# A change to a kernel

A Trainium2 kernel in raw Bass. Each change is traced through the code before it is run; then its result is given, and at the end why.

## The inputs

From the reference program:

~~~python
D_MODEL = 1024
BATCH = 1
SEQ = 512
DEPTH = 2
DEC_BATCH = 8
DEC_SEQ = 16
PAST_LEN = 512
CHUNK = 64
D_MIX = D_MODEL
H_A = 8
HEAD_DIM = 64
N_KV = 2
GROUP = H_A // N_KV
H_IDX = 8
D_IDX = 64
TOPK_MAX = 256
Q_BLOCK = 128
NUM_BUCKETS = 32
MAX_DISTANCE = 128
H_B = 4
DK_B = 64
DV_B = 64
C_CONV = 256
CONV_W = 31
D_FF = 2816
EPS = 1e-6
WIDTH_A = H_A * HEAD_DIM
WIDTH_B = H_B * DV_B
WIDTH_C = C_CONV
SPLIT_SIZES = (H_A * HEAD_DIM, N_KV * HEAD_DIM, N_KV * HEAD_DIM, H_IDX * D_IDX, D_IDX, H_IDX,
               H_B * DK_B, H_B * DK_B, H_B * DV_B, H_B * DV_B, 2 * C_CONV)
D_IN = sum(SPLIT_SIZES)
SPLIT_POINTS = tuple(int(v) for v in np.cumsum(SPLIT_SIZES)[:-1])
kernel_name = "hybrid_stream_dsa_hgrn2_conv_step"
_drawn_inputs = setup_inputs
def setup_inputs(seed: int = 0) -> dict:
    key = jax.random.key(seed)
    ks = jax.random.split(key, 32)
    f32 = jnp.float32
    nrm = lambda k, shape, scale: jax.random.normal(k, shape, f32) * scale
    gain = lambda k, shape: 1.0 + 0.05 * jax.random.normal(k, shape, f32)
    return {
        "x_prompt": nrm(ks[0], (BATCH, SEQ, D_MODEL), 1.0),
        "x_sample": nrm(ks[1], (DEC_BATCH, DEC_SEQ, D_MODEL), 1.0),
        "cache_attn_k": nrm(ks[2], (DEPTH, DEC_BATCH, PAST_LEN, N_KV, HEAD_DIM), 1.0),
        "cache_attn_v": nrm(ks[3], (DEPTH, DEC_BATCH, PAST_LEN, N_KV, HEAD_DIM), 1.0),
        "cache_idx_k": nrm(ks[4], (DEPTH, DEC_BATCH, PAST_LEN, D_IDX), 1.0),
        "state_hgrn": nrm(ks[5], (DEPTH, DEC_BATCH, H_B, DK_B, DV_B), 0.5),
        "state_conv": nrm(ks[6], (DEPTH, DEC_BATCH, CONV_W - 1, C_CONV), 0.5),
        "norm_ffn1": gain(ks[7], (DEPTH, 2, D_MODEL)),
        "ffn1_w_gate_up": nrm(ks[8], (DEPTH, D_MODEL, 2 * D_FF), D_MODEL ** -0.5),
        "ffn1_w_down": nrm(ks[9], (DEPTH, D_FF, D_MODEL), D_FF ** -0.5),
        "norm_mix": gain(ks[10], (DEPTH, 2, D_MODEL)),
        "w_in": nrm(ks[11], (DEPTH, D_MODEL, D_IN), D_MODEL ** -0.5),
        "w_out": nrm(ks[12], (DEPTH, D_MIX, D_MODEL), D_MIX ** -0.5),
        "rel_bias": nrm(ks[13], (NUM_BUCKETS, H_A), 0.5),
        "hgrn_lb_logits": nrm(ks[14], (DEPTH, H_B * DK_B), 1.0),
        "hgrn_gnorm": gain(ks[15], (DEPTH, DV_B)),
        "conv_w": nrm(ks[16], (DEPTH, CONV_W, C_CONV), CONV_W ** -0.5),
        "conv_b": nrm(ks[17], (DEPTH, C_CONV), 0.02),
        "conv_ln_g": gain(ks[18], (DEPTH, C_CONV)),
        "conv_ln_b": nrm(ks[19], (DEPTH, C_CONV), 0.02),
        "norm_ffn2": gain(ks[20], (DEPTH, 2, D_MODEL)),
        "ffn2_w_gate_up": nrm(ks[21], (DEPTH, D_MODEL, 2 * D_FF), D_MODEL ** -0.5),
        "ffn2_w_down": nrm(ks[22], (DEPTH, D_FF, D_MODEL), D_FF ** -0.5),
    }
def setup_inputs(seed=0):
    import zlib
    import numpy as np
    out = dict(_drawn_inputs(seed))
    spreads = {}
    factors = {'conv_ln_b': 2.763}
    for name, (base, spread) in spreads.items():
        noise = np.random.default_rng([zlib.crc32(name.encode()), seed]).standard_normal(out[name].shape)
        drawn = base * np.exp(spread * noise) if base else spread * noise
        out[name] = __import__('jax').numpy.asarray(drawn.astype(out[name].dtype))
    for name, factor in factors.items():
        out[name] = (out[name] * factor).astype(out[name].dtype)
    return out
~~~

## The kernel

This version passes the check below. Parts that the changes do not touch are left out, as marked.

~~~python
from contextlib import ExitStack
import concourse.bass as bass
from concourse import mybir
F32 = mybir.dt.float32
F32R = mybir.dt.float32r
I32 = mybir.dt.int32
ALU = mybir.AluOpType
ACT = mybir.ActivationFunctionType
DEPTH, D, DFF = 2, 1024, 2816
SEQ, NS, LS, PAST = 512, 8, 16, 512
TOK = SEQ + NS * LS
KD = D // 128
# ... lines 13 to 18 left out
QI, KI, KA, VA, IB, QA, QB, FB, GB, CA, CG, SPARE = 0, 4, 5, 6, 7, 9, 13, 15, 17, 19, 21, 23
# ... lines 20 to 22 left out
TOPK_P, TOPK_S = SEQ // 4, (PAST + LS) // 4
# ... lines 24 to 29 left out
NREL = 656
P_FFN1, P_PREV, P_MIX, P_MIXED, P_FFN2, P_FFN1D = 0, 8, 16, 24, 32, 40
P_TAP, P_CB, P_LNG, P_LNB, P_GN = 48, 48 + 2 * TAPS, 50 + 2 * TAPS, 52 + 2 * TAPS, 54 + 2 * TAPS
# ... lines 33 to 39 left out
LEAD_BANK = 3
# ... lines 41 to 46 left out
        self.streams = name == "b"
        self.np = 128 * sum(t < 4 for t in tiles)
class Block:
    def __init__(self, kind, b, tile, c, nk, at, first=False, last=False):
        self.kind, self.b, self.tile, self.c, self.nk, self.at = kind, b, tile, c, nk, at
        self.first, self.last = first, last
class Stage:
    def __init__(self, kind, layer, group, half=0):
        self.kind, self.layer, self.group, self.half = kind, layer, group, half
        self.blocks, self.lead, self.ys = [], None, None
EARLY, LATE = range(0, 12), range(12, 15)
def build(nc, ins, outs):
    stack = ExitStack()
    with stack:
        def sb(name, shape, dt=F32):
            return stack.enter_context(nc.sbuf_tensor(name, shape, dt))
        sems, totals = {}, {}
        def sem(name):
            if name not in sems:
                sems[name] = stack.enter_context(nc.semaphore(name))
            return sems[name]
# ... lines 68 to 71 left out
            def at(self, n):
                return self.sem, self.base + n
# ... lines 74 to 79 left out
        A = Group("a", 384, 0, (0, 1, 2))
# ... lines 81 to 94 left out
        stage = sb("stage", [128, 2, WTILE])
        wr = sb("wr", [128, 3, 2, WBLOCK], F32R)
        sg = sb("sg", [128, 2, A.n])
        sq_x = sb("sq_x", [128, 2, A.n])
        sq_y = sb("sq_y", [128, A.n])
        ssum_x = sb("ssum_x", [128, A.n])
# ... lines 101 to 109 stand in the diff
        lb_all = sb("lb_all", [128, DEPTH, 4])
        SHARED = 3840
        shared = sb("shared", [128, SHARED])
        for g in groups:
            g.rs_tok = sb(f"rs_tok_{g.name}", [128, g.nt])
            g.y_tok = sb(f"y_tok_{g.name}", [128, g.nt])
        ps = stack.enter_context(nc.psum_tensor("ps", [128, 8, 512], F32))
# ... lines 117 to 132 left out
                names = "abcd"[:len(shape)]
                return v.rearrange(f"p ({' '.join(names)}) -> p {' '.join(names)}", **dict(zip(names, shape)))
# ... lines 135 to 148 stand in the diff
        HREL = NREL // 2
        w_in = [sem(f"w_in{j}") for j in range(2)]
# ... lines 151 to 176 left out
        def run(st, start=0, end=None):
            nonlocal n_hid
            mine = []
# ... lines 180 to 210 left out
        for source, _, _, _, n in tiles:
# ... lines 212 to 221 left out
        def load_tile(sp, n):
            for at, size, src in tiles[n][0]:
                sp.dma_start(stage[:, n % 2, at:at + size], src).then_inc(w_in[n % 2], 16)
        def load_behind(sp, n):
            _, b0, count, _, tile = tiles[n]
# ... lines 227 to 229 left out
        def split_hi(act, n):
            if n < n_blocks:
                b = blocks[n]
                act.wait_ge(w_in[b.tile % 2], landed[b.tile])
                act.activation(split_of(b, 0), raw_of(b), ACT.Copy).then_inc(w_hi, 1)
        def split_lo(dve, n):
            if n < n_blocks:
                b = blocks[n]
                dve.wait_ge(w_hi, n + 1)
                dve.tensor_tensor(split_of(b, 1), raw_of(b), split_of(b, 0).bitcast(F32), ALU.subtract).then_inc(w_lo, 1)
# ... lines 240 to 244 left out
        class Lead:
# ... lines 246 to 296 left out
            def act(self, act, tick):
                g = self.g
                k = tick - 3
                if tick == 0 and self.ys:
                    act.wait_ge(*(self.y_step.at(2) if self.folded else self.y_total.at(1)))
                    src = g.y_tok[:] if self.folded else ps[:, LEAD_BANK, 0:g.nt]
                    act.activation(g.y_tok[:], src, ACT.Sqrt, bias=EPS / self.factor ** 2,
                                   scale=1.0 / (D * self.factor ** 2)).then_inc(self.y_root.sem, 1)
                elif 0 <= k < KD and self.pre is not None:
                    act.wait_ge(*self.x_ready.at(k + 1))
                    act.activation(g.hr[:, 0, k], g.x[:, k], ACT.Identity,
                                   scale=self.gain(self.pre, k)).then_inc(self.hi.sem, 1)
                    if k >= 3:
                        act.wait_ge(*self.summed.at(k - 2))
                    dst = ssum_x[:, 0:g.n] if k == 0 else sq_x[:, k % 2, 0:g.n]
                    act.activation(dst, g.x[:, k], ACT.Square).then_inc(self.squared.sem, 1)
                elif tick == 12 and self.pre is not None:
                    act.wait_ge(*self.total.at(1))
                    act.activation(g.rs_tok[:], ps[:, LEAD_BANK, 0:g.nt], ACT.Sqrt, bias=EPS,
                                   scale=1.0 / D).then_inc(self.root.sem, 1)
# ... lines 317 to 332 left out
            def dve(self, dve, tick):
# ... lines 334 to 348 left out
                elif 0 <= k <= KD:
                    if k < KD:
                        if self.ys:
                            if k + 1 < KD:
                                self.scale_y(dve, k + 1)
# ... lines 354 to 360 stand in the diff
                        dve.scalar_tensor_tensor(out=g.hr[:, 1, k - 1], in0=g.x[:, k - 1],
                                                 scalar=self.gain(self.pre, k - 1),
                                                 in1=g.hr[:, 0, k - 1].bitcast(F32), op0=ALU.mult,
                                                 op1=ALU.subtract).then_inc(self.split.sem, 1)
                elif tick == 13 and self.pre is not None:
                    dve.wait_ge(*self.root.at(1))
                    dve.reciprocal(g.rs_tok[:], g.rs_tok[:]).then_inc(self.rec.sem, 1)
        class MixLead:
# ... lines 369 to 377 left out
            def act(self, act, tick):
# ... lines 379 to 383 left out
                for k in MIX_ORDER[3 * tick:3 * tick + 3]:
                    act.activation(g.hr[:, 0, k], g.proj[:, MIX_SLOT[k]], ACT.Copy).then_inc(self.hi.sem, 1)
# ... lines 386 to 393 left out
        def keys_of(t):
            return 128 * (t + 1)
        class Mixer:
            def __init__(self, l, group, lead, p0, prev):
                self.l, self.g, self.lead, self.p0, self.prev = l, group, lead, p0, prev
                g, n, s = group, group.n, group.streams
                self.streams = s
# ... lines 401 to 413 stand in the diff
                self.copies = len(self.prompt) + s
                self.kt_at = 384 if s else 0
                pg = g.proj
                self.pg = pg
                self.qp, self.kp, self.gate, self.f = (pg[:, c:c + 2] for c in (QB, FB, GB, IB))
                self.yc, self.sqc = pg[:, CA:CA + 2], pg[:, CG:CG + 2]
# ... lines 420 to 460 left out
                else:
# ... lines 462 to 466 left out
                    self.pt = pg[:, KA:KA + 2]
                self.nbm = 3 if s else 4
                np_, nu, nl = len(self.prompt), self.nu, self.nl
# ... lines 470 to 476 stand in the diff
                self.ic_in = [Signal(f"sel_ic_in{j}", 16 * s) for j in range(NS)]
# ... lines 478 to 522 left out
            def cols(self, t):
                c = 128 * t - self.kt_at
                return slice(c, c + 128)
# ... lines 526 to 535 left out
            def keys(self, u):
                kind, t, _ = self.units[u]
                return keys_of(t) if kind == "p" else LALL
            def out_bank(self, u):
                kind, t, _ = self.units[u]
# ... lines 541 to 558 left out
            def sp(self, sp, T):
# ... lines 560 to 577 left out
                if u is not None and self.units[u][0] == "p":
# ... lines 579 to 587 left out
                    table = ins["table"]
# ... lines 589 to 596 left out
            def sp_streams(self, sp, T):
# ... lines 598 to 621 left out
                if T == self.att - 2:
                    sp.wait_ge(*self.scored.at(self.scored_to[-1]))
                    table = ins["table"]
# ... lines 625 to 646 left out
            def values_in(self, sp, b):
                sp.dma_start(flat(self.vcb[:, b % 3]), ins["vc"][self.l, b]).then_inc(self.vc_in[b % 3].sem, 16)
            def pe(self, pe, T):
                g, pg, s = self.g, self.pg, self.streams
                if T == 3:
                    self.placed(pe, KI)
                    for i, t in enumerate(self.rows):
                        mm = pe.transpose(ps[:, 7, 128 * i:128 * i + 128], pg[:, KI, self.cols(t)], ident)
                    mm.then_inc(self.wi_mm.sem, 1)
                    if s:
                        pe.wait_ge(ident_in, 16)
                        pe.matmul(ps[:, 4, 0:128], headsel[64:72, :], pg[64:72, KI, 128:256], start=True,
                                  stop=True).then_inc(self.wi_mm.sem, 1)
# ... lines 660 to 675 stand in the diff
                    b = T - 10
                    pe.wait_ge(*self.relu_done.at(self.nl + b + 1))
                    pe.matmul(ps[:, 6, :], self.wall[:, b], self.rb[:, (self.nl + b) % 3, 0:PAST], start=(b == 0),
                              stop=(b == NS - 1))
                    pe.matmul(ps[:, 7, 0:LS], self.wall[:, b], self.rb[:, (self.nl + b) % 3, PAST:], start=(b == 0),
                              stop=(b == NS - 1)).then_inc(self.mixed.sem, 1)
                if T == 23:
                    pe.wait_ge(evac, self.p0 + NPROJ)
                    pe.wait_ge(*self.relu_done.at(self.nl + (NS if s else 0)))
# ... lines 685 to 694 left out
                if T == self.os_at:
                    pe.wait_ge(*self.h_squared.at(g.nt))
                    pe.wait_ge(*self.h_copied.at(g.nt))
# ... lines 698 to 706 stand in the diff
                if T == self.ln_at + 3:
                    pe.wait_ge(*self.csq.at(2))
                    pe.wait_ge(*self.mean_ready.at(1))
                    for gg in range(2):
                        mm = pe.matmul(ps[:, bank, 0:g.n], ones[:], self.sqc[:, gg], start=(gg == 0), stop=(gg == 1))
                    mm.then_inc(self.cvar_mm.sem, 1)
                if s and T == self.att - 1:
                    pe.wait_ge(*self.oroot.at(1))
                    for b in range(NS):
                        mm = pe.transpose(ps[0:LS, 5 + b // 4, 128 * (b % 4):128 * (b % 4) + 128],
# ... lines 717 to 724 stand in the diff
                u = self.unit_at(T, 4)
                if u is not None:
                    self.values(pe, u)
            def stream_logits(self, pe, b):
# ... lines 729 to 732 left out
                pe.wait_ge(*self.relu_done.at(self.nl + b))
                new = slice(128 + LS * b, 128 + LS * b + LS)
                new_kid = slice(SEQ + LS * b, SEQ + LS * b + LS)
# ... lines 736 to 742 stand in the diff
                g = self.g
                if i == 0:
# ... lines 745 to 752 left out
                for t in range(g.nt if LEVELS[i] <= 8 else len(self.prompt)):
                    cols = slice(128 * t, 128 * t + 128)
# ... lines 755 to 760 left out
            def o_within(self, pe, t, bank):
                for gg in range(2):
                    for r in (0, 64):
                        hd = gg + 2 * (r // 64)
# ... lines 765 to 788 left out
            def pe_states(self, pe, k):
# ... lines 790 to 809 left out
                if not s and 0 <= t < 3:
                    pe.wait_ge(*self.state.at(11))
                    bank = (7, 6, 5)[t]
# ... lines 813 to 822 left out
                if s and ph == 0 and 0 <= j < 4:
# ... lines 824 to 832 left out
                    for i in range(4):
                        b = 4 * half + i
                        at = 128 + LS * b
                        for r in (0, 64):
                            mm = pe.matmul(ps[r:r + 64, 4, 128 * gg + LS * b:128 * gg + LS * b + LS],
                                           self.s0q[r:r + 64, j % 2, i, r:r + 64], self.qp[r:r + 64, gg, at:at + LS],
                                           start=(j == 0 and i == 0), stop=False, skip_group_check=True)
# ... lines 840 to 862 stand in the diff
                    pe.matmul(ps[r:r + 64, 5, :], qs, self.bm[r:r + 64, u % 3], start=True, stop=False,
                              skip_group_check=True)
                    pe.matmul(ps[r:r + 64, 6, 0:LS], qs, self.pg[r:r + 64, KA, new], start=True, stop=False,
                              skip_group_check=True)
                pe.matmul(ps[:, 5, :], self.rowsel[:, u % 3], self.msk_s[:, 0:PAST], start=False, stop=True,
                          skip_group_check=True)
                pe.matmul(ps[:, 6, 0:LS], self.rowsel[:, u % 3], self.msk_s[:, PAST:], start=False, stop=True,
                          skip_group_check=True).then_inc(self.s_done.sem, 1)
            def turn(self, pe, u):
                kind, t, _ = self.units[u]
# ... lines 873 to 880 stand in the diff
                    mm = pe.transpose(ps[:, 7, 128 * kt:128 * kt + 128], self.pb[:, u % 3, 128 * kt:128 * kt + 128], ident)
                if kind == "s":
                    mm = pe.transpose(ps[0:LS, 3, 0:128], self.pb[:, u % 3, PAST:], ident)
                mm.then_inc(self.turned.sem, 1)
            def values(self, pe, u):
                kind, t, hd = self.units[u]
                pe.wait_ge(*self.pt_ready.at(u + 1))
                bank = self.out_bank(u)
# ... lines 889 to 901 left out
                for r in (0, 64):
# ... lines 903 to 906 left out
                    mm = pe.matmul(o, self.vnew[0:LS, b, r:r + 64], self.ptn[0:LS, u % 2, r:r + 64], start=False, stop=True)
                mm.then_inc(self.pv_done.sem, 1)
            def act(self, act, T):
                g, pg, s = self.g, self.pg, self.streams
                mine = slice(g.c0, g.c0 + g.n)
# ... lines 912 to 924 stand in the diff
                    if n >= 3:
                        act.wait_ge(*self.weighed.at(n - 2))
                    act.activation(self.rb[:, n % 3, 0:keys], ps[:, 5 + n % 3, 0:keys], ACT.Relu).then_inc(
                        self.relu_done.sem, 1)
                if s and T == 7:
                    self.placed(act, QI + 3)
                    act.activation(self.qis.rearrange("p b (h i) -> p b h i", h=4),
                                   pg[:, QI:QI + 4, 128:256].rearrange("p h (b i) -> p b h i", b=NS),
                                   ACT.Copy).then_inc(self.qis_ready.sem, 1)
                b = T - 9
                if s and 0 <= b < NS:
                    n = self.nl + b
                    act.wait_ge(*self.logits.at(n + 1))
# ... lines 938 to 941 left out
                    act.activation(self.rb[:, n % 3], flat(ps[:, 4:6])[:, 0:LALL], ACT.Relu).then_inc(self.relu_done.sem, 1)
# ... lines 943 to 946 left out
                if T == 13 and s:
                    act.activation(self.up[:, :, 0:TAPS - 1], conv_tail[:], ACT.Copy).then_inc(self.glu_ready.sem, 1)
                if T == 14 and not s:
                    act.wait_ge(*self.glu_ready.at(3))
                    act.activation(conv_tail[:], self.up[:, :, g.np:], ACT.Copy).then_inc(self.tail.sem, 1)
                for m in self.taps_at(T):
                    self.scale_tap(act, m)
                if T == 24:
# ... lines 955 to 957 left out
                    act.activation(flat(self.kp), flat(self.kp), ACT.Sigmoid, scale=-1.0).then_inc(self.sig_k.sem, 1)
# ... lines 959 to 963 left out
                if T == self.os_at:
# ... lines 965 to 971 stand in the diff
                if T == self.ln_at + 2:
# ... lines 973 to 975 left out
                if T == self.ln_at + 3:
                    act.wait_ge(*self.cvar_mm.at(1))
                    act.wait_ge(*self.kv_out.at(48))
                    act.activation(self.crs, ps[:, bank, 0:g.n], ACT.Sqrt, bias=EPS, scale=1.0 / 256).then_inc(
                        self.croot.sem, 1)
                if T == self.ln_at + 7:
                    for gg in range(2):
                        act.wait_ge(*self.cnorm.at(gg + 1))
                        act.activation(self.yc[:, gg], self.yc[:, gg], ACT.Silu,
                                       bias=par[:, self.l, P_LNB + gg:P_LNB + gg + 1],
                                       scale=par[:, self.l, P_LNG + gg:P_LNG + gg + 1]).then_inc(self.conv_done.sem, 1)
# ... lines 987 to 992 left out
                if u is not None:
                    keys = self.keys(u)
                    act.wait_ge(*self.low_ready.at(u + 1))
                    act.activation(self.pb[:, u % 3, 0:keys], self.pb[:, u % 3, 0:keys], ACT.Exp, scale=-1.0,
                                   bias=self.low[:, u:u + 1], accum_out=self.norm[:, u:u + 1]).then_inc(self.exp_done.sem, 1)
                u = self.unit_at(T, 3)
                if u is not None:
                    kind = self.units[u][0]
                    keys = min(self.keys(u), PAST)
# ... lines 1002 to 1009 left out
            def scale_tap(self, act, m):
# ... lines 1011 to 1018 left out
                dst = self.product[:, n % 2] if w else self.yc[:, gg]
                tap = par[:, self.l, P_TAP + m:P_TAP + m + 1]
                bias = par[:, self.l, P_CB + gg:P_CB + gg + 1] if w == 0 else 0.0
# ... lines 1022 to 1026 left out
            def act_states(self, act, k):
                g, s, pg = self.g, self.streams, self.pg
# ... lines 1029 to 1039 left out
                if s and ph == 0 and 0 <= j < 4:
# ... lines 1041 to 1045 left out
                    for i in range(4):
                        b = 4 * half + i
                        done = act.activation(self.kstm[:, i], self.kst_of(1)[:, 128 * gg:128 * gg + 128], ACT.Copy,
                                              scale=batchmask[:, b:b + 1])
# ... lines 1050 to 1260 left out
            def keep(self, dve, i, t):
                dst = self.sc[:, t].rearrange("p (a g i) -> p a g i", a=2, g=2)
                src = self.pair_of(t).rearrange("p a (g i) -> p a g i", g=2)
# ... lines 1264 to 1330 left out
            def lowest(self, dve, u):
                kind, t, _ = self.units[u]
                keys = self.keys(u)
                dve.wait_ge(*self.s_done.at(u + 1))
                if u >= 3:
# ... lines 1336 to 1342 stand in the diff
                    src, bias = flat(ps[:, 5:7])[:, 0:keys], toeps[:]
                dve.tensor_tensor_reduce(out=self.pb[:, u % 3, 0:keys], in0=src, in1=bias, scale=-0.125, scalar=3.0e38,
                                         op0=ALU.add, op1=ALU.min,
                                         accum_out=self.low[:, u:u + 1]).then_inc(self.low_ready.sem, 1)
            def copy_out(self, dve, u):
                kind, t, hd = self.units[u]
# ... lines 1349 to 1419 left out
        def opens(st, b):
            return b is st.blocks[0] and (st.kind == P or st in (stages["f1a", 0], stages["f2b", 0], stages["f2b", 1]))
        def second(st, b):
            return b is st.blocks[1] and opens(st, st.blocks[0])
        STORED = 16 * 2 * KD
# ... lines 1425 to 1441 stand in the diff
                        ahead = b.b + 3
                        if ahead < n_blocks:
                            _, b0, count, _, n = tiles[blocks[ahead].tile]
# ... lines 1445 to 1451 left out
                    last_b.sp(sp, tick)
# ... lines 1453 to 1469 stand in the diff
                        if b.b == 0:
# ... lines 1471 to 1490 left out
                        if opens(st, b):
# ... lines 1492 to 1518 stand in the diff
                        split_hi(act, b.b + 3)
# ... lines 1520 to 1524 left out
                        elif b.kind == "u":
                            act.wait_ge(evac, b.b + 1)
                            act.activation(g.hid[:, 0, b.at], sg[:, 1, 0:g.n], ACT.Copy).then_inc(hid_hi, 1)
                        elif b.kind in "do" and b.last:
                            act.wait_ge(evac, b.b + 1)
                            d, ys = b.at, st.ys
                            if d == 1 and ys.before is not None:
                                act.wait_ge(*ys.before.lead.y_total.at(1))
                            if d >= 2:
# ... lines 1534 to 1539 stand in the diff
                        for part, tick in beside(b):
                            part.act(act, tick)
                for tick in EARLY:
                    last_b.act(act, tick)
# ... lines 1544 to 1557 stand in the diff
                        if b.b == 0:
                            for tick in EARLY:
# ... lines 1560 to 1567 left out
                            part.pool(pool, tick)
                for tick in EARLY:
# ... lines 1570 to 1583 stand in the diff
                    for b in mine:
# ... lines 1585 to 1590 stand in the diff
                            st.lead.dve(dve, 13)
                            split_lo(dve, b.b + 3)
# ... lines 1593 to 1595 left out
                        src = ps[:, b.b % 3, 0:g.n]
                        if b is st.blocks[0] and st.kind != O:
                            dve.wait_ge(*st.lead.rs_done.at(1))
                        if b.kind == "g":
                            dve.tensor_tensor(sg[:, 0, 0:g.n], src, g.rs[:], ALU.mult).then_inc(evac, 1)
# ... lines 1601 to 1603 left out
                        elif b.kind == "u":
# ... lines 1605 to 1607 left out
                            dve.tensor_tensor(sg[:, 1, 0:g.n], sg[:, 0, 0:g.n], src, ALU.mult).then_inc(evac, 1)
# ... lines 1609 to 1613 left out
                        elif b.kind == "p":
                            dve.tensor_tensor(g.proj[:, b.at], src, g.rs[:], ALU.mult).then_inc(evac, 1)
                        elif b.kind == "o" or b.first:
                            dve.tensor_copy(g.y[:, b.at], src).then_inc(evac, 1)
                        else:
                            dve.tensor_tensor(g.y[:, b.at], g.y[:, b.at], src, ALU.add).then_inc(evac, 1)
                        for part, tick in beside(b):
                            part.dve(dve, tick)
# ... lines 1622 to 1628 stand in the diff
                            dve.tensor_tensor(t_lbe[:, 6:8], l1, t_lbm[:, 0:2], ALU.subtract).then_inc(lb_step, 1)
                        if b.b == 10:
                            dve.wait_ge(lb_step, 4)
                            dve.tensor_tensor(t_lbm[:, 0:2], l0, l1, ALU.add).then_inc(lb_step, 1)
                            dve.wait_ge(lb_step, 5)
                            dve.reciprocal(t_lbm[:, 2:4], t_lbm[:, 0:2]).then_inc(lb_step, 1)
                            dve.wait_ge(lb_step, 6)
                            dve.tensor_tensor(t_lbe[:, 4:6], l0, t_lbm[:, 2:4], ALU.mult).then_inc(lb_step, 1)
                            dve.tensor_tensor(t_lbe[:, 6:8], l1, t_lbm[:, 2:4], ALU.mult).then_inc(lb_step, 1)
                            dve.wait_ge(lb_step, 8)
                            dve.tensor_tensor(t_lb[:, 2:4], t_lbe[:, 4:6], t_lbe[:, 6:8], ALU.add).then_inc(lb_step, 1)
                            dve.tensor_tensor(lb_all[:, 0, 0:2], t_lbe[:, 4:6], t_lbe[:, 4:6],
                                              ALU.subtract).then_inc(lb_step, 1)
                            dve.wait_ge(lb_step, 9)
                            dve.tensor_tensor(lb_all[:, 1, 0:2], t_lb[:, 2:4], t_lbe[:, 4:6],
                                              ALU.subtract).then_inc(lb_step, 1)
                            dve.wait_ge(lb_step, 11)
# ... lines 1646 to 1649 left out
def _constants(np):
# ... lines 1651 to 1657 left out
    for hd in range(8):
        hs[64 + hd] = (head == hd) * WI_SCALE
    bm = p[:, None] // 16 == np.arange(8)[None, :]
# ... lines 1661 to 1674 left out
def kernel(**inputs):
# ... lines 1676 to 1680 left out
    consts, wsel, rowsel, levels, hot = _constants(np)
# ... lines 1682 to 1684 left out
    def pairs(w):
        l, _, n = w.shape
# ... lines 1687 to 1705 left out
    before = np.concatenate([gains[5][:1], gains[5]], 0)
# ... lines 1707 to 1711 left out
    params = np.concatenate(last[:1] + [before] + last[1:], 2)
    lb = v["hgrn_lb_logits"].reshape(DEPTH, 2, 128).transpose(2, 0, 1).reshape(128, 4)
# ... lines 1714 to 1734 left out
    args, ins, outs = {}, {}, {}
# ... lines 1736 to 1738 left out
        ins[name] = nc.dram_tensor(f"in_{name}", args[f"in_{name}"].shape, dt, kind="ExternalInput").ap()
    ins["table"] = nc.dram_tensor("bias_table", (8, 128, NREL), _mybir.dt.float32, kind="Internal").ap()
    for name, shape in shapes.items():
        outs[name] = nc.dram_tensor(f"out_{name}", shape, _mybir.dt.float32, kind="ExternalOutput").ap()
# ... lines 1743 to 1759 left out
~~~

## The check

Each version is built for the chip and then run in the instruction-level simulator with its race detector on. The run must end, and the outputs must be finite and agree with the reference within bounds. A version can fail by a data race, a semaphore race, a deadlock, NaN or inf, wrong values, a read of memory that it has not written, or a refusal by the build. The simulator fills memory that was never written with NaN and refuses most reads of bytes that still belong to an earlier tile.

## Change 1, to the kernel above

~~~diff
--- before.py
+++ after.py
@@ -101,9 +101,8 @@
         par = sb("par", [128, DEPTH + 1, NPAR])
         cst = sb("cst", [128, NCONST])
         ones = sb("ones", [128, 128])
-        kz = sb("kz", [128, 2, SEQ])
-        kiz = sb("kiz", [128, SEQ])
-        kid = sb("kid", [128, TOK])
+        kk = sb("kk", [128, TOK])
+        ka = sb("ka", [128, SEQ])
         tok_v = sb("tok_v", [128, 4, 128])
         carry = sb("carry", [128, 2, 128])
         conv_tail = sb("conv_tail", [128, 2, TAPS - 1])
@@ -135,14 +134,14 @@
         def flat(view):
             return view.rearrange("p a n -> p (a n)")
         stored = sem("stored")
-        const_in, par_in, ident_in, table_ready, table_out = (
-            sem(n) for n in ("const_in", "par_in", "ident_in", "table_ready", "table_out"))
-        lb_step, table_mm, x_in_a, x_in_b, zeroed = (
-            sem(n) for n in ("lb_step", "table_mm", "x_in_a", "x_in_b", "zeroed"))
+        par_first, const_in, par_in, ident_in, table_ready, table_out = (
+            sem(n) for n in ("par_first", "const_in", "par_in", "ident_in", "table_ready", "table_out"))
+        lb_step, table_mm, x_in_b, zeroed = (sem(n) for n in ("lb_step", "table_mm", "x_in_b", "zeroed"))
+        x_in_a = [sem(f"x_in_a{j}") for j in range(4)]
         scratch = flat(B.proj)
         t_rows = scratch[:, 0:8 * NREL].rearrange("p (h n) -> p h n", h=8)
-        t_hot = scratch[0:32, 8 * NREL:9 * NREL]
-        t_rel = scratch[0:32, 9 * NREL:9 * NREL + 8]
+        t_hot = scratch[:, 8 * NREL:8 * NREL + NREL // 2]
+        t_rel = scratch[:, 9 * NREL:9 * NREL + 8]
         t_lb = scratch[:, 9 * NREL + 8:9 * NREL + 12]
         t_lbe = scratch[:, 9 * NREL + 12:9 * NREL + 20]
         t_lbm = scratch[:, 9 * NREL + 20:9 * NREL + 24]
@@ -354,7 +353,10 @@
                             dve.wait_ge(*self.scaled.at(k + 1))
                             dve.tensor_tensor(g.x[:, k], g.x[:, k], g.y[:, k], ALU.add).then_inc(self.x_ready.sem, 1)
                         else:
-                            dve.wait_ge(x_in_b if g.streams else x_in_a, 16 * (k + 1))
+                            if g.streams:
+                                dve.wait_ge(x_in_b, 16 * KD)
+                            else:
+                                dve.wait_ge(x_in_a[k // 2], 16)
                             dve.sem_inc(self.x_ready.sem, 1)
                     if k and self.pre is not None:
                         dve.wait_ge(*self.hi.at(k))
@@ -401,13 +403,13 @@
                 self.prompt = [t for t in g.tiles if t < 4]
                 self.rows = [t for t in self.prompt if t]
                 self.logit_units = [(t, hd) for h in range(4) for t in self.rows for hd in (2 * h, 2 * h + 1)]
-                self.units = [("p", t, hd) for t in self.prompt for hd in range(8)]
+                self.units = [("p", t, hd) for t in self.prompt for hd in (0, 4, 1, 5, 2, 6, 3, 7)]
                 if s:
                     self.units += [("s", b, 0) for b in range(NS)]
                 self.nu, self.nl = len(self.units), len(self.logit_units)
                 self.lv0 = 27
                 self.kst_at = self.lv0 + 14
-                self.os_at = 53 if s else 49
+                self.os_at = 53 if s else 48
                 self.ln_at = 57
                 self.att = 57 if s else 49
                 self.nt = 80 if s else 78
@@ -470,7 +472,7 @@
                 every = nl + (NS if s else 0)
                 (self.kid_ready, self.wi_mm, self.wi_ready, self.logits, self.relu_done, self.weighed, self.barred,
                  self.masks) = (Signal(f"sel_{name}", c) for name, c in (
-                     ("kid_ready", 4), ("wi_mm", 2 if s else 1), ("wi_ready", 1), ("logits", every), ("relu_done", every),
+                     ("kid_ready", 3), ("wi_mm", 2 if s else 1), ("wi_ready", 1), ("logits", every), ("relu_done", every),
                      ("weighed", nl), ("barred", 2), ("masks", 2 if s else 3)))
                 (self.wall_ready, self.tabs_in, self.mixed, self.qis_ready) = (Signal(f"sel_{name}", c * s) for name, c in (
                     ("wall_ready", 1), ("tabs_in", 16), ("mixed", NS), ("qis_ready", 1)))
@@ -660,16 +662,15 @@
                 for n in self.logits_at(T):
                     t, hd = self.logit_units[n]
                     if n == 0:
-                        pe.wait_ge(*self.kid_ready.at(4))
-                        pe.wait_ge(zeroed, 5)
+                        pe.wait_ge(*self.kid_ready.at(2))
                         self.placed(pe, QI + 3)
                     elif n == 2:
                         pe.wait_ge(*self.wi_ready.at(1))
-                    if n >= 3:
-                        pe.wait_ge(*self.relu_done.at(n - 2))
-                    ki = kid if hd % 2 else kiz
-                    pe.matmul(ps[:, 5 + n % 3, 0:keys_of(t)], pg[:, QI + hd // 2, self.cols(t)], ki[:, 0:keys_of(t)],
-                              start=True, stop=True).then_inc(self.logits.sem, 1)
+                    if n >= 2 and n % 2 == 0:
+                        pe.wait_ge(*self.relu_done.at(n - 1))
+                    r = 64 * (hd % 2)
+                    pe.matmul(ps[:, 5 + n % 3, 0:keys_of(t)], pg[r:r + 64, QI + hd // 2, self.cols(t)],
+                              kk[r:r + 64, 0:keys_of(t)], start=True, stop=True).then_inc(self.logits.sem, 1)
                 if s and 0 <= T - 9 < NS:
                     self.stream_logits(pe, T - 9)
                 if s and 0 <= T - 10 < NS:
@@ -698,9 +699,11 @@
                     for gg in range(2):
                         mm = pe.matmul(self.osum(gg), blk, self.osq[:, gg], start=True, stop=True)
                     mm.then_inc(self.osum_mm.sem, 1)
-                bank = 3 if s else 4
+                bank = 6 if s else 4
                 if T == self.ln_at:
                     pe.wait_ge(*self.tap_added.at(2 * (TAPS - 1)))
+                    if s:
+                        pe.wait_ge(*self.vnew_ready.at(2))
                     for gg in range(2):
                         mm = pe.matmul(ps[:, bank, 0:g.n], ones[:], self.yc[:, gg], start=(gg == 0), stop=(gg == 1))
                     mm.then_inc(self.mean_mm.sem, 1)
@@ -717,8 +720,10 @@
                                           pg[:, VA, 128 + LS * b:128 + LS * b + LS], ident)
                     mm.then_inc(self.vnew_mm.sem, 1)
                 u = self.unit_at(T, 0)
-                if u is not None:
-                    self.scores(pe, u)
+                if u is not None and self.units[u][0] == "s":
+                    self.scores_stream(pe, u)
+                elif u is not None and u % 2 == 0:
+                    self.scores_pair(pe, u)
                 u = self.unit_at(T, 3)
                 if u is not None:
                     self.turn(pe, u)
@@ -736,7 +741,7 @@
                 for r in (0, 64):
                     qs = self.qis[r:r + 64, b]
                     pe.matmul(ps[r:r + 64, 4, :], qs, self.icb[r:r + 64, b], start=True, stop=True)
-                    mm = pe.matmul(ps[r:r + 64, 5, 0:LS], qs, self.pg[0:64, KI, new] if r == 0 else kid[64:128, new_kid],
+                    mm = pe.matmul(ps[r:r + 64, 5, 0:LS], qs, self.pg[0:64, KI, new] if r == 0 else kk[64:128, new_kid],
                                    start=True, stop=True)
                 mm.then_inc(self.logits.sem, 1)
             def level(self, pe, i):
@@ -840,23 +845,27 @@
                     mm.then_inc(self.os_mm.sem, 1)
                 if s and k == 10:
                     self.o_within(pe, 1, 4)
-            def scores(self, pe, u):
-                kind, t, hd = self.units[u]
+            def scores_pair(self, pe, u):
                 if u == 0:
                     pe.wait_ge(*self.oroot.at(1))
+                    pe.wait_ge(*self.kid_ready.at(3))
                     if self.streams:
                         pe.wait_ge(*self.vnew_ready.at(2))
                 else:
                     pe.wait_ge(*self.low_ready.at(u))
-                if kind == "p":
-                    pe.matmul(ps[:, 5, 0:keys_of(t)], self.pg[:, QA + hd % 4, self.cols(t)], kz[:, hd // 4, 0:keys_of(t)],
-                              start=True, stop=True).then_inc(self.s_done.sem, 1)
-                    return
-                b = t
+                for n in (u, u + 1):
+                    _, t, hd = self.units[n]
+                    r = 64 * (hd // 4)
+                    pe.matmul(ps[:, (5, 3)[n % 2], 0:keys_of(t)], self.pg[r:r + 64, QA + hd % 4, self.cols(t)],
+                              ka[r:r + 64, 0:keys_of(t)], start=True, stop=True).then_inc(self.s_done.sem, 1)
+            def scores_stream(self, pe, u):
+                b = self.units[u][1]
+                pe.wait_ge(*self.low_ready.at(u))
                 new = slice(128 + LS * b, 128 + LS * b + LS)
                 if b == 0:
                     pe.wait_ge(*self.qas_ready.at(1))
                     pe.wait_ge(*self.masks.at(2))
+                    pe.wait_ge(*self.croot.at(1))
                 pe.wait_ge(*self.bm_in[u % 3].at(self.landed[u]))
                 for r in (0, 64):
                     qs = self.qas[r:r + 64, b]
@@ -873,8 +882,6 @@
                 pe.wait_ge(*self.p_ready.at(u + 1))
                 if u:
                     pe.wait_ge(*self.pt_ready.at(u))
-                if kind == "s" and t == 0:
-                    pe.wait_ge(*self.croot.at(1))
                 if u == 0:
                     pe.wait_ge(*self.h_copied.at(self.g.nt))
                 for kt in range(t + 1 if kind == "p" else 4):
@@ -912,13 +919,11 @@
                 prompt = slice(g.c0, g.c0 + g.np)
                 if T == 1:
                     self.placed(act, KI)
-                    act.activation(kid[64:128, mine], pg[0:64, KI], ACT.Copy).then_inc(self.kid_ready.sem, 1)
-                    act.activation(kiz[0:64, prompt], pg[0:64, KI, 0:g.np], ACT.Copy).then_inc(self.kid_ready.sem, 1)
+                    act.activation(kk[0:64, prompt], pg[0:64, KI, 0:g.np], ACT.Copy).then_inc(self.kid_ready.sem, 1)
+                    act.activation(kk[64:128, mine], pg[0:64, KI], ACT.Copy).then_inc(self.kid_ready.sem, 1)
                 if T == 2:
                     self.placed(act, KA)
-                    for gg in range(2):
-                        act.activation(kz[64 * gg:64 * gg + 64, gg, prompt], pg[64 * gg:64 * gg + 64, KA, 0:g.np],
-                                       ACT.Copy).then_inc(self.kid_ready.sem, 1)
+                    act.activation(ka[:, prompt], pg[:, KA, 0:g.np], ACT.Copy).then_inc(self.kid_ready.sem, 1)
                 for n in self.logits_at(T):
                     keys = keys_of(self.logit_units[n][0])
                     act.wait_ge(*self.logits.at(n + 1))
@@ -965,7 +970,7 @@
                     act.wait_ge(*self.osum_mm.at(1))
                     src = ps[:, 5:7, 0:g.n] if s else ps[:, 3:5, 0:g.n]
                     act.activation(self.f, src, ACT.Sqrt, bias=EPS, scale=1.0 / 64).then_inc(self.oroot.sem, 1)
-                bank = 3 if s else 4
+                bank = 6 if s else 4
                 if T == self.ln_at:
                     act.wait_ge(*self.mean_mm.at(1))
                     act.activation(self.mean, ps[:, bank, 0:g.n], ACT.Copy, scale=1.0 / 256).then_inc(self.mean_ready.sem, 1)
@@ -1336,7 +1341,7 @@
                     dve.wait_ge(*self.turned.at(u - 2))
                 if kind == "p":
                     dve.wait_ge(*self.bias_ready.at(u + 1))
-                    src, bias = ps[:, 5, 0:keys], self.bm[:, u % self.nbm, 0:keys]
+                    src, bias = ps[:, (5, 3)[u % 2], 0:keys], self.bm[:, u % self.nbm, 0:keys]
                 else:
                     if t == 0:
                         dve.wait_ge(*self.toeps_in.at(128))
@@ -1425,17 +1430,20 @@
         with nc.Block() as block:
             @block.sync
             def _(sp):
-                for dst, src in ((t_rel, ins["rel_bias"]), (t_hot, ins["bucket_hot"]), (t_lbe[:, 0:4], ins["lb"])):
-                    sp.dma_start(dst, src).then_inc(const_in, 16)
-                for l in range(DEPTH + 1):
+                sp.dma_start(par[:, 0], ins["params"][0]).then_inc(par_first, 16)
+                load_tile(sp, 0)
+                for j in range(4):
+                    sp.dma_start(A.x[:, 2 * j:2 * j + 2], ins["x"][:, 2 * j:2 * j + 2, 0:A.n]).then_inc(x_in_a[j], 16)
+                load_tile(sp, 1)
+                sp.dma_start(cst[:], ins["consts"]).then_inc(ident_in, 16)
+                for l in range(1, DEPTH + 1):
                     sp.dma_start(par[:, l], ins["params"][l]).then_inc(par_in, 16)
                 for k in range(KD):
-                    sp.dma_start(A.x[:, k], ins["x"][:, k, 0:A.n]).then_inc(x_in_a, 16)
-                for n in range(2):
-                    load_tile(sp, n)
-                sp.dma_start(cst[:], ins["consts"]).then_inc(ident_in, 16)
-                for k in range(KD):
                     sp.dma_start(B.x[:, k], ins["x"][:, k, A.n:TOK]).then_inc(x_in_b, 16)
+                for c in range(2):
+                    sp.dma_start(t_rel[64 * c:64 * c + 32], ins["rel_bias"]).then_inc(const_in, 16)
+                    sp.dma_start(t_hot[64 * c:64 * c + 32], ins["bucket_hot"][:, c * HREL:(c + 1) * HREL]).then_inc(const_in, 16)
+                sp.dma_start(t_lbe[:, 0:4], ins["lb"]).then_inc(const_in, 16)
                 load_behind(sp, 0)
                 for st, mine in runs:
                     for b in mine:
@@ -1453,17 +1461,18 @@
                 sp.wait_ge(stored, STORED)
             @block.tensor
             def _(pe):
-                pe.wait_ge(const_in, 48)
-                for h in range(8):
-                    if h >= 4:
-                        pe.wait_ge(table_ready, h - 3)
+                pe.wait_ge(ident_in, 16)
+                pe.wait_ge(zeroed, 1)
+                def table_row(h):
+                    if h == 0:
+                        pe.wait_ge(const_in, 80)
+                    elif h >= 2:
+                        pe.wait_ge(table_ready, h - 1)
                     for c in range(2):
-                        mm = pe.matmul(ps[:, 2 * (h % 4) + c, 0:HREL], t_rel[:, h:h + 1].to_broadcast([32, 128]),
-                                       t_hot[:, c * HREL:(c + 1) * HREL], start=True, stop=True)
+                        r = slice(64 * c, 64 * c + 32)
+                        mm = pe.matmul(ps[:, 4 + 2 * (h % 2) + c, 0:HREL], t_rel[r, h:h + 1].to_broadcast([32, 128]),
+                                       t_hot[r], start=True, stop=True)
                     mm.then_inc(table_mm, 1)
-                pe.wait_ge(table_ready, 8)
-                pe.wait_ge(ident_in, 16)
-                pe.wait_ge(zeroed, 5)
                 for st, mine in runs:
                     g = st.group
                     for b in mine:
@@ -1492,27 +1501,25 @@
                             st.lead.pe(pe, 12)
                         if second(st, b):
                             st.lead.pe(pe, 14)
+                        if 20 <= b.b < 28:
+                            table_row(b.b - 20)
                         for part, tick in beside(b):
                             part.pe(pe, tick)
                 for tick in EARLY:
                     last_b.pe(pe, tick)
             @block.scalar
             def _(act):
-                act.wait_ge(par_in, 16 * (DEPTH + 1))
-                for n in range(3):
+                act.wait_ge(par_first, 16)
+                for n in range(2):
                     split_hi(act, n)
-                for h in range(8):
-                    act.wait_ge(table_mm, h + 1)
-                    act.activation(t_rows[:, h].rearrange("p (c n) -> p c n", c=2),
-                                   ps[:, 2 * (h % 4):2 * (h % 4) + 2, 0:HREL], ACT.Copy, scale=8.0).then_inc(table_ready, 1)
-                act.wait_ge(table_ready, 8)
-                act.dma_start(ins["table"].rearrange("h p n -> p h n"), t_rows).then_inc(table_out, 16)
                 for st, mine in runs:
                     g = st.group
                     for b in mine:
                         if b.b == 0:
                             for tick in EARLY:
                                 st.lead.act(act, tick)
+                            split_hi(act, 2)
+                            act.wait_ge(par_in, 16 * DEPTH)
                         if opens(st, b):
                             st.lead.act(act, 12)
                         act.wait_ge(used, b.b + 1)
@@ -1534,6 +1541,15 @@
                                 act.wait_ge(*ys.summed.at(d - 1))
                             act.activation(sq_y[:, 0:g.n] if d else g.ssum_y[:], g.y[:, d], ACT.Square).then_inc(
                                 ys.squared.sem, 1)
+                        if 20 <= b.b < 28:
+                            h = b.b - 20
+                            act.wait_ge(table_mm, h + 1)
+                            act.activation(t_rows[:, h].rearrange("p (c n) -> p c n", c=2),
+                                           ps[:, 4 + 2 * (h % 2):6 + 2 * (h % 2), 0:HREL], ACT.Copy,
+                                           scale=8.0).then_inc(table_ready, 1)
+                        if b.b == 28:
+                            act.wait_ge(table_ready, 8)
+                            act.dma_start(ins["table"].rearrange("h p n -> p h n"), t_rows).then_inc(table_out, 16)
                         if b.b == 9:
                             act.wait_ge(lb_step, 3)
                             act.activation(t_lbe[:, 0:4], t_lbe[:, 4:8], ACT.Exp).then_inc(lb_step, 1)
@@ -1544,14 +1560,6 @@
             @block.gpsimd
             def _(pool):
                 pool.memset(ones[:], 1.0).then_inc(zeroed, 1)
-                pool.wait_ge(zeroed, 1)
-                pool.memset(kid[0:64], 0.0).then_inc(zeroed, 1)
-                pool.wait_ge(zeroed, 2)
-                pool.memset(kiz[64:128], 0.0).then_inc(zeroed, 1)
-                for gg in range(2):
-                    pool.wait_ge(zeroed, 3 + gg)
-                    pool.memset(kz[64 * (1 - gg):64 * (1 - gg) + 64, gg], 0.0).then_inc(zeroed, 1)
-                pool.wait_ge(zeroed, 5)
                 for st, mine in runs:
                     g = st.group
                     for b in mine:
@@ -1570,14 +1578,14 @@
                     last_b.pool(pool, tick)
             @block.vector
             def _(dve):
-                dve.wait_ge(par_in, 16 * (DEPTH + 1))
+                dve.wait_ge(par_first, 16)
                 l0, l1 = t_lbe[:, 0:2], t_lbe[:, 2:4]
                 late_lo = None
                 def hidden_lo(b, g):
                     dve.wait_ge(hid_hi, b.hid + 1)
                     dve.tensor_tensor(g.hid[:, 1, b.at], sg[:, 1, 0:g.n], g.hid[:, 0, b.at].bitcast(F32),
                                       ALU.subtract).then_inc(hid_ready, 1)
-                for n in range(3):
+                for n in range(2):
                     split_lo(dve, n)
                 for st, mine in runs:
                     g = st.group
@@ -1585,6 +1593,8 @@
                         if b.b == 0:
                             for tick in EARLY:
                                 st.lead.dve(dve, tick)
+                            split_lo(dve, 2)
+                            dve.wait_ge(par_in, 16 * DEPTH)
                         if b is stages["f1b", 0].blocks[0]:
                             dve.wait_ge(table_out, 16)
                         if opens(st, b):
@@ -1622,7 +1632,7 @@
                         if not opens(st, b):
                             split_lo(dve, b.b + 3)
                         if b.b == 8:
-                            dve.wait_ge(const_in, 48)
+                            dve.wait_ge(const_in, 80)
                             dve.tensor_tensor(t_lbm[:, 0:2], l0, l1, ALU.max).then_inc(lb_step, 1)
                             dve.wait_ge(lb_step, 1)
                             dve.tensor_tensor(t_lbe[:, 4:6], l0, t_lbm[:, 0:2], ALU.subtract).then_inc(lb_step, 1)
~~~

### Trace

1. Hunks in order.
 - Buffers: `kz`, `kiz`, `kid` become `kk` [128,640] and `ka` [128,512].
 - Semaphores: `par_first` added, `x_in_a` becomes four; `t_rel` gets two partition copies, `t_hot` one half of its columns at each of the two places.
 - Lead: the x waits change.
 - Mixer: prompt head order 0,4,1,5,2,6,3,7; `os_at` of A 49 to 48; `kid_ready` 4 to 3.
 - PE: logits on 64 rows; stream LN bank 3 to 6; scores in pairs, banks 5 and 3; the `croot` wait moves.
 - ACT: copies into `kk` and `ka`, LN bank. DVE: source bank of `lowest`.
 - SP: load order. PE/ACT: table rows move to blocks 20 to 27, banks 4 to 7.
 - Pool: four memsets go. ACT/DVE: the third split and the par wait move.

2. Is every new semaphore count reachable? `const_in`: c=0,1 give two DMAs each, plus `lb`: 5*16 = 80, the value in `pe.wait_ge(const_in, 80)` and in the DVE wait at block 8. `par_in`: l=1,2 gives 32 = 16*DEPTH. `par_first`: 16. Each `x_in_a[j]` receives one 16. `x_in_b` receives 128 = 16*KD. `zeroed` reaches 1 by the `ones` memset, and PE waits for 1. The counts agree.

3. Are x and par landed before use? For k=0,1 the wait is `x_in_a[0]`, for k=6,7 `x_in_a[3]`; each DMA moves slots 2j and 2j+1. The opening lead uses layer 0 gains, covered by `par_first` on ACT and DVE. The remaining par rows are waited for before block 0's body. The full-increment rule of the Trainium skill's DMA page (Bandwidth & Descriptors) is met by one semaphore per A load.

4. Can the moved third split block? ACT issues splits 0 and 1, the lead ticks, then split 2; DVE does the same for the low part. PE needs block 2 only after blocks 0 and 1. SP has issued tiles 0 and 1 with no wait in front. No printed wait makes the EARLY ticks depend on split 2, so the cycle does not form.

5. Who writes `kk` before the logits? ACT at T=1 writes `kk[0:64, prompt]`, then `kk[64:128, mine]`, giving `kid_ready` 2. PE waits for 2 at n=0. For head 1, r=64: rows 64:128 of `pg` times rows 64:128 of `kk`, both at the same partitions. The old zero half contributed nothing. Stream logits read `kk[64:128, new_kid]`, columns 512 onward, written by B's `mine`. Tile 3's earlier prompt keys come from group A's copies, made in an earlier mixer.

6. Logit banks: n=2 waits for `relu_done` 1 and writes bank 7; n=3 writes bank 5, whose reader n=0 is done. n=4 waits for 3 and writes bank 6 (reader n=1), n=5 writes bank 7 (reader n=2). For even n, n-1 covers n-3 and n-2, exactly the readers of both banks. Neighbours on row tiles 0 and 64 write different banks, as the row-tile rule requires.

7. Is the `ka` product equal to the old one? The key copy keeps both halves; head h uses rows 0:64 and h+4 rows 64:128, both from `QA + h`. `kid_ready` 3 is waited for at u=0. Each tile has eight units, so pairs start even and never cross a tile or reach the streams. At u=2, `low_ready` 2 means both previous banks were read. `lowest` uses `(5, 3)[u % 2]`, matching PE. The first stream unit, u=8, waits for 8, so bank 3 is free before its transposes.

8. Do bias, normalisation and output follow the new head order? `values` and `copy_out` unpack `hd` from `units`. The table DMA lines (within 589 to 596) and the bodies of those routines are left out, so nothing more can be set down.

9. Stream LN in bank 6: `vnew` transposes at T=56 use banks 5 and 6; PE waits for `vnew_ready` 2 before the mean at T=57. Prompt scores use 5 and 3. Bank 6 is next written by `scores_stream`, behind `croot`. If prompt values use bank 6, the first comes at T=61 behind `pt_ready`. Would the early `vnew_ready` wait form a cycle? Only if its producer ran at T=57 after ACT's `mean_mm` wait; the producing lines are left out, while the transposes are a tick earlier.

10. `os_at` 48 in A: PE waits for all of `h_squared` and `h_copied`, then writes banks 3 and 4 and the root is taken. Scores at T=49 wait for `oroot`. The tick in which the squares are issued is not printed. If it were after ACT's tick 48 wait, a hang would follow; the printed lines do not show that.

11. Bank 3 is also `LEAD_BANK`. Can a lead's total or root meet an odd prompt score in it? Old A used bank 3 only for the group sums in the printed code, and LN there sits in bank 4. New A holds bank 3 from T=49 for 24 units. Waits on `low_ready` order scores among themselves, not against a lead's later reader. Whether `beside` puts a lead near those ticks is decided in unprinted lines. Old B already held bank 3 to the end of its stream transposes, which shows leads kept off that late range in B, not in A. This stays the largest exposure.

12. Table rows: h=0 uses banks 4,5; h=1 banks 6,7; h=2 waits for `table_ready` 1. ACT evacuates h at block 20+h. K is 32 at partitions 0 and 64, with separate banks for the two row tiles. `t_hot` is 328 wide = HREL, ends at column 5576 and meets no `t_rel`. The store at block 28 waits for 8, and DVE still waits for `table_out` before f1b. Blocks themselves use banks 0 to 2. That place closes.

13. The printed counts, banks and operands fit one another. The riskiest new access is the odd score in bank 3: against earlier scores `low_ready.at(u)` closes it, and against leads it depends on where the schedule puts them. The forecast leans to a pass, with a PSUM race in bank 3 as the main alternative and a hang from the moved ticks behind it.

Verdict before the run: it passes the check (chance of passing: 62 in 100).

### Result

The version passed the check. It also gave the right result on a Trainium2 chip.

## Why change 1 passed

A near version failed with a semaphore race:

~~~text
SemaphoreRace: DVE (I-26919) waits for semaphore $109 x_in_a >= 16, which can be met by SP (I-59) (incremented it to 16) and also by SP (I-66) (incremented it to 128): on hardware the wait may pass after either.
~~~

From that version to this one:

~~~diff
--- before.py
+++ after.py
@@ -137,6 +137,6 @@
         par_first, const_in, par_in, ident_in, table_ready, table_out = (
             sem(n) for n in ("par_first", "const_in", "par_in", "ident_in", "table_ready", "table_out"))
-        lb_step, table_mm, x_in_a, x_in_b, zeroed = (
-            sem(n) for n in ("lb_step", "table_mm", "x_in_a", "x_in_b", "zeroed"))
+        lb_step, table_mm, x_in_b, zeroed = (sem(n) for n in ("lb_step", "table_mm", "x_in_b", "zeroed"))
+        x_in_a = [sem(f"x_in_a{j}") for j in range(4)]
         scratch = flat(B.proj)
         t_rows = scratch[:, 0:8 * NREL].rearrange("p (h n) -> p h n", h=8)
@@ -354,5 +354,8 @@
                             dve.tensor_tensor(g.x[:, k], g.x[:, k], g.y[:, k], ALU.add).then_inc(self.x_ready.sem, 1)
                         else:
-                            dve.wait_ge(x_in_b if g.streams else x_in_a, 16 * (k + 1))
+                            if g.streams:
+                                dve.wait_ge(x_in_b, 16 * KD)
+                            else:
+                                dve.wait_ge(x_in_a[k // 2], 16)
                             dve.sem_inc(self.x_ready.sem, 1)
                     if k and self.pre is not None:
@@ -1430,6 +1433,6 @@
                 sp.dma_start(par[:, 0], ins["params"][0]).then_inc(par_first, 16)
                 load_tile(sp, 0)
-                for k in range(KD):
-                    sp.dma_start(A.x[:, k], ins["x"][:, k, 0:A.n]).then_inc(x_in_a, 16)
+                for j in range(4):
+                    sp.dma_start(A.x[:, 2 * j:2 * j + 2], ins["x"][:, 2 * j:2 * j + 2, 0:A.n]).then_inc(x_in_a[j], 16)
                 load_tile(sp, 1)
                 sp.dma_start(cst[:], ins["consts"]).then_inc(ident_in, 16)
~~~

The change could most easily have broken at the chunked load of `A.x`, because the lead starts on the first chunk while later ones are in flight. In the passing version each load has its own semaphore, shared by the two waits for its slots: SP increments `x_in_a[j]` once by 16, and DVE executes `dve.wait_ge(x_in_a[k // 2], 16)`, so only the DMA for slots 2j and 2j+1 can meet it.

The near version issued KD = 8 DMAs on one `x_in_a`, 8*16 = 128 in total, and waited for `16 * (k + 1)`. The message names the first of these waits, `x_in_a >= 16`, as one that SP (I-59), incrementing to 16, or SP (I-66), incrementing to 128, can meet. The rule is in the message and in the Trainium skill's page DMA: Bandwidth & Descriptors: DMAs of one queue are not ordered in completion, each SDMA engine adds its own +1, and two in flight on one semaphore can fill each other's count.

The unchanged kernel had the same eight DMAs and the same wait, but DVE first waited for `par_in, 16 * (DEPTH + 1)`, whose loads were issued before those of `A.x`, and then ran three `split_lo`, which wait on `w_hi` and so, through ACT, on weight tiles issued after `A.x`. The second of these may be what kept the message away; no run shown isolates it, and no printed line makes one `A.x` load wait for another. For `x_in_b` the wait is now the full total, `16 * KD`, which no partial set of DMAs reaches.

The trace in hindsight. The forecast was right. Step 3 decided it: it pairs each `x_in_a[j]` with its two slots and cites one semaphore per load. It does not say that a shared count would have failed, and it leaves out that `x_in_b` is safe because the wait is for all 128; step 2 has that count. Step 8 stops at left-out bodies, and steps 9, 10 and 11 leave doubts on left-out lines: the `vnew_ready` producer, the tick of the squares, and leads against odd scores in bank 3. The passing run met no hang and no bank conflict in the simulator, and the chip's result was right; neither shows which line orders bank 3 against the leads.

To carry over. When loads in flight share a semaphore and a consumer starts on the first of them, check that no wait can be met by one of them and also by another, as a wait on that load's own semaphore or for the total of all of them cannot; recheck this when an earlier wait before the consumer is removed.
